# A change to a kernel

A Trainium2 kernel in Tile for eight cores. Each change is traced through the code before it is run; then its result is given, and at the end why.

## The inputs

From the reference program:

~~~python
D_MODEL = 2048
BATCH = 1
SEQ = 256
DEPTH = 1
GRID_W = 64
N_MEM = 256
HEAD_DIM = 128
NA_HEADS = 8
NA_WIN_ROWS = 8
NA_WIN_COLS = 16
SG_GROUPS = 4
SG_CHUNK = 128
MEM_HEADS = 4
D_NA = NA_HEADS * HEAD_DIM
D_SG = SG_GROUPS * HEAD_DIM
D_MEM = MEM_HEADS * HEAD_DIM
D_MIX = D_NA + D_SG + D_MEM
D_IN = 3 * D_NA + 2 * D_SG + D_MEM
D_FF = 5632
EPS = 1e-6
NEG_INF = -1e30
kernel_name = "hybrid_natten_gmlp_memxattn_macaron"
_drawn_inputs = setup_float32
def setup_float32(seed: int = 0) -> dict:
    key = jax.random.key(0)
    ks = jax.random.split(key, 32)
    L = DEPTH
    def nrm(k, shape, scale):
        return jax.random.normal(k, shape, jnp.float32) * scale
    def gain(k, shape):
        return 1.0 + 0.05 * jax.random.normal(k, shape, jnp.float32)
    return {
        "x": nrm(ks[0], (BATCH, SEQ, D_MODEL), 1.0),
        "mem": nrm(ks[1], (BATCH, N_MEM, D_MODEL), 1.0),
        "ffn1_norm_pre": gain(ks[2], (L, D_MODEL)),
        "ffn1_w_gate_up": nrm(ks[3], (L, D_MODEL, 2 * D_FF), D_MODEL ** -0.5),
        "ffn1_w_down": nrm(ks[4], (L, D_FF, D_MODEL), D_FF ** -0.5),
        "ffn1_norm_post": gain(ks[5], (L, D_MODEL)),
        "mix_norm_pre": gain(ks[6], (L, D_MODEL)),
        "mem_norm": gain(ks[7], (L, D_MODEL)),
        "w_in": nrm(ks[8], (L, D_MODEL, D_IN), D_MODEL ** -0.5),
        "w_mem_kv": nrm(ks[9], (L, D_MODEL, 2 * D_MEM), D_MODEL ** -0.5),
        "na_rpb": nrm(ks[10], (L, NA_HEADS, 2 * NA_WIN_ROWS - 1, 2 * NA_WIN_COLS - 1), 0.1),
        "sg_ln_gain": gain(ks[11], (L, SG_GROUPS, HEAD_DIM)),
        "sg_ln_bias": nrm(ks[12], (L, SG_GROUPS, HEAD_DIM), 0.02),
        "sg_w_spatial": nrm(ks[13], (L, SG_GROUPS, SG_CHUNK, SG_CHUNK), SG_CHUNK ** -0.5),
        "sg_b_spatial": nrm(ks[14], (L, SG_GROUPS, SG_CHUNK), 0.02),
        "out_norm_na": gain(ks[15], (L, D_NA)),
        "out_norm_sg": gain(ks[16], (L, D_SG)),
        "out_norm_mem": gain(ks[17], (L, D_MEM)),
        "w_out": nrm(ks[18], (L, D_MIX, D_MODEL), D_MIX ** -0.5),
        "mix_norm_post": gain(ks[19], (L, D_MODEL)),
        "ffn2_norm_pre": gain(ks[20], (L, D_MODEL)),
        "ffn2_w_gate_up": nrm(ks[21], (L, D_MODEL, 2 * D_FF), D_MODEL ** -0.5),
        "ffn2_w_down": nrm(ks[22], (L, D_FF, D_MODEL), D_FF ** -0.5),
        "ffn2_norm_post": gain(ks[23], (L, D_MODEL)),
        "final_norm": gain(ks[24], (L, D_MODEL)),
    }
def setup_float32(seed=0):
    import zlib
    import numpy as np
    out = dict(_drawn_inputs(seed))
    spreads = {}
    factors = {'sg_ln_gain': 3.228,
     'sg_ln_bias': 8.0,
     'sg_b_spatial': 8.0,
     'out_norm_sg': 3.215,
     'out_norm_mem': 3.365,
     'ffn2_norm_post': 3.634}
    for name, (base, spread) in spreads.items():
        noise = np.random.default_rng([zlib.crc32(name.encode()), seed]).standard_normal(out[name].shape)
        drawn = base * np.exp(spread * noise) if base else spread * noise
        out[name] = __import__('jax').numpy.asarray(drawn.astype(out[name].dtype))
    for name, factor in factors.items():
        out[name] = (out[name] * factor).astype(out[name].dtype)
    return out
def setup_inputs():
    return {k: jnp.asarray(v).astype(jnp.bfloat16) for k, v in setup_float32(0).items()}
~~~

## The kernel

This version passes the check below.

~~~python
from concourse import bass, mybir
BF = mybir.dt.bfloat16
F32 = mybir.dt.float32
A = mybir.AluOpType
AF = mybir.ActivationFunctionType
AX = mybir.AxisListType
ALL = [list(range(8))]
D = 2048
KT = 16
EPS = 1e-6
NEG = -1e30
SCALE = 128 ** -0.5
def input_shard_spec():
    return {}
class K:
    def __init__(self, tc, ins, out):
        self.tc, self.nc, self.ins, self.out = tc, tc.nc, ins, out
    def consts(self):
        nc, cp = self.nc, self.cp
        self.ident = cp.tile([128, 128], BF, name="ident")
        nc.gpsimd.memset(self.ident[:], 0.0)
        nc.gpsimd.affine_select(out=self.ident[:], in_=self.ident[:], compare_op=A.not_equal, fill=1.0,
                                base=0, pattern=[[-1, 128]], channel_multiplier=1)
        self.flip = cp.tile([128, 128], BF, name="flip")
        nc.gpsimd.memset(self.flip[:], 0.0)
        for s in (63, 191):
            nc.gpsimd.affine_select(out=self.flip[:], in_=self.flip[:], compare_op=A.not_equal, fill=1.0,
                                    base=-s, pattern=[[1, 128]], channel_multiplier=1)
        nc.gpsimd.memset(self.flip[0:64, 64:128], 0.0)
        nc.gpsimd.memset(self.flip[64:128, 0:64], 0.0)
        self.bd = cp.tile([128, 16, 8], F32, name="bd")
        nc.gpsimd.memset(self.bd[:], 1.0 / D)
        nc.gpsimd.affine_select(out=self.bd[:], in_=self.bd[:], compare_op=A.is_ge, fill=0.0,
                                base=0, pattern=[[-8, 16], [0, 8]], channel_multiplier=1)
        nc.gpsimd.affine_select(out=self.bd[:], in_=self.bd[:], compare_op=A.is_ge, fill=0.0,
                                base=7, pattern=[[8, 16], [0, 8]], channel_multiplier=-1)
        self.mhalf = cp.tile([128, 16], F32, name="mhalf")
        nc.gpsimd.memset(self.mhalf[:], -0.5)
        self.bd16 = cp.tile([128, 16], F32, name="bd16")
        nc.gpsimd.tensor_scalar(out=self.bd16[:], in0=self.bd[:, :, 0], scalar1=D / 8.0, scalar2=None, op0=A.mult)
        self.ones128 = cp.tile([128, 128], F32, name="ones128")
        nc.gpsimd.memset(self.ones128[:], 1.0)
        self.ones = cp.tile([128, 1], BF, name="ones")
        nc.gpsimd.memset(self.ones[:], 1.0)
    def load(self, us, out, in_):
        self.loads.append((us, out, in_))
    def pull(self, us, after=None):
        while self.loads and us > 0:
            t, o, i = self.loads.pop(0)
            us -= t
            d = self.nc.sync.dma_start(out=o, in_=i)
            if after is not None:
                self.tc.add_manual_dep(d.ins, after.ins.name, mybir.DependencyInfo(
                    mybir.DependencyClass.Sync, mybir.DependencyReason.DATA), reason="load behind exchange")
                after = None
    def load_x(self):
        nc, cp, q = self.nc, self.cp, self.nc.sync
        self.rows = cp.tile([16, 128], BF, name="rows")
        self.xin = [self.xp.tile([128, D], BF, name="xin") for _ in range(2)]
        q.dma_start(out=self.xin[0][:, 0:1024], in_=self.ins["x"][0, 0:128, 0:1024])
        q.dma_start(out=self.xin[0][:, 1024:2048], in_=self.ins["x"][0, 0:128, 1024:2048])
        q.dma_start(out=self.rows[0:16, :], in_=self.ins["ffn1_norm_pre"][0].rearrange("(k f) -> k f", f=128))
    def load_x1(self):
        self.nc.sync.dma_start(out=self.xin[1][:], in_=self.ins["x"][0, 128:256, :])
    def load_small1(self):
        nc, cp, ins, pid, grp = self.nc, self.cp, self.ins, self.pid, self.grp
        q = nc.sync
        self.rows2 = cp.tile([64, 128], BF, name="rows2")
        nc.gpsimd.memset(self.rows2[:], 0.0)
        q.dma_start(out=self.rows2[0:16, :], in_=ins["mem_norm"][0].rearrange("(k f) -> k f", f=128))
        q.dma_start(out=self.rows2[32:33, :], in_=ins["out_norm_na"][0:1, bass.ds(pid * 128, 128)])
        q.dma_start(out=self.rows2[33:34, :], in_=ins["out_norm_sg"][0:1, bass.ds(grp * 128, 128)])
        q.dma_start(out=self.rows2[34:35, :], in_=ins["out_norm_mem"][0:1, bass.ds(grp * 128, 128)])
        self.xres = []
        for hf in range(2):
            t = cp.tile([128, 256], BF, name=f"xres{hf}")
            q.dma_start(out=t[:], in_=ins["x"][0, bass.ds(pid * 16 + hf * 128, 16), :].rearrange("t (c f) -> t c f", f=256))
            self.xres.append(t)
        self.g = {}
        self.load_gain("ffn1_norm_post")
        self.load_gain("mix_norm_pre")
    def load_gain(self, n):
        t = self.cp.tile([128, 256], BF, name="g_" + n)
        a = self.ins[n][0, 0:1]
        self.nc.sync.dma_start(out=t[:], in_=bass.AP(a.tensor, 0, [[0, 16], [256, 8], [1, 256]]))
        self.g[n] = t
    def load_small2(self):
        nc, cp, ins, pid, grp = self.nc, self.cp, self.ins, self.pid, self.grp
        q = nc.sync
        self.lng = cp.tile([128, 128], BF, name="lng")
        self.lnb = cp.tile([128, 128], BF, name="lnb")
        self.bsb = cp.tile([128, 128], BF, name="bsb")
        self.wsr = cp.tile([128, 128], BF, name="wsr")
        for t, n in ((self.lng, "sg_ln_gain"), (self.lnb, "sg_ln_bias"), (self.bsb, "sg_b_spatial")):
            q.dma_start(out=t[:], in_=ins[n][0, bass.ds(grp, 1), :].broadcast_to([128, 128]))
        q.dma_start(out=self.wsr[:], in_=ins["sg_w_spatial"][0, bass.ds(grp, 1), :, :].rearrange("o p q -> (o p) q"))
        self.bmr = []
        a = ins["na_rpb"][0, bass.ds(pid, 1), 0:1, 0:1]
        for hf in range(2):
            t = cp.tile([128, 4, 64], BF, name=f"bmr{hf}")
            for rr in range(2):
                r = hf * 2 + rr
                src = bass.AP(a.tensor, a.offset + ((7 - r) * 31 - 48), [[1, 64], [31, 4], [1, 64]])
                q.dma_start(out=t[rr * 64:(rr + 1) * 64], in_=src)
            self.bmr.append(t)
        for n in ("mix_norm_post", "ffn2_norm_pre", "ffn2_norm_post", "final_norm"):
            self.load_gain(n)
    def col_gains(self, rows, name):
        nc = self.nc
        n = rows.shape[0]
        ps = self.ptp.tile([128, n], BF, name="tp")
        nc.tensor.transpose(ps[:], rows[:], self.ident[0:n, 0:n])
        t = self.cp.tile([128, n], F32, name=name)
        nc.vector.tensor_copy(t[:], ps[:])
        return t
    def prep_late(self):
        nc, cp = self.nc, self.cp
        ps = self.ptp.tile([128, 128], BF, name="tp")
        nc.tensor.transpose(ps[:], self.wsr[:], self.ident[:])
        self.wsT = cp.tile([128, 128], BF, name="wsT")
        nc.scalar.copy(self.wsT[:], ps[:])
        self.bm = []
        for hf in range(2):
            psb = self.ptp.tile([128, 256], F32, name="tp")
            nc.tensor.matmul(psb[:], self.flip[:], self.bmr[hf][:].rearrange("p a b -> p (a b)"), start=True, stop=True)
            t = cp.tile([128, 4, 64], F32, name=f"bm{hf}")
            nc.scalar.copy(t[:].rearrange("p a b -> p (a b)"), psb[:])
            for rr in range(2):
                v = t[rr * 64:(rr + 1) * 64]
                nc.gpsimd.affine_select(out=v[:, :, 16:64], in_=v[:, :, 16:64], compare_op=A.is_gt, fill=NEG,
                                        base=8 - 16, pattern=[[0, 4], [-1, 48]], channel_multiplier=1)
                nc.gpsimd.affine_select(out=v[:, :, 0:48], in_=v[:, :, 0:48], compare_op=A.is_ge, fill=NEG,
                                        base=8, pattern=[[0, 4], [1, 48]], channel_multiplier=-1)
            self.bm.append(t)
    def rsqrt(self, dst, src, n=1):
        self.nc.gpsimd.tensor_tensor(out=dst, in0=src, in1=self.mhalf[:, 0:n], op=A.pow)
    def transpose_x(self, hf, xT, gcol):
        nc = self.nc
        x = self.xin[hf]
        for k4 in range(4):
            ps = self.pacc.tile([128, 4, 128], BF, name="acc")
            for kk in range(4):
                k = k4 * 4 + kk
                nc.tensor.transpose(ps[:, kk, :], x[:, k * 128:(k + 1) * 128], self.ident[:])
            o = xT[:, k4 * 4:k4 * 4 + 4, hf * 128:(hf + 1) * 128]
            if k4 % 2 == 0:
                nc.vector.tensor_tensor(out=o, in0=ps[:], in1=gcol[:, k4 * 4:k4 * 4 + 4].unsqueeze(2).broadcast_to([128, 4, 128]), op=A.mult)
            else:
                for kk in range(4):
                    k = k4 * 4 + kk
                    nc.scalar.activation(o[:, kk, :], ps[:, kk, :], AF.Copy, scale=gcol[:, k:k + 1])
    def tok_r(self, x):
        nc = self.nc
        ss = self.sm.tile([128, 4], F32, name="nss")
        for i in range(2):
            j = self.bp.tile([128, 8, 128], BF, name="part", bufs=3)
            nc.scalar.activation(j[:].rearrange("p a b -> p (a b)"), x[:, i * 1024:(i + 1) * 1024], AF.Square, accum_out=ss[:, i:i + 1])
        nc.vector.tensor_tensor(out=ss[:, 2:3], in0=ss[:, 0:1], in1=ss[:, 1:2], op=A.add)
        nc.vector.tensor_scalar(out=ss[:, 1:2], in0=ss[:, 2:3], scalar1=1.0 / D, scalar2=EPS, op0=A.mult, op1=A.add)
        self.rsqrt(ss[:, 2:3], ss[:, 1:2])
        return ss[:, 2:3]
    def bcast_r(self, r, rbc):
        nc = self.nc
        dg = self.sm.tile([128, 128], F32, name="dg")
        nc.vector.tensor_scalar(out=dg[:], in0=self.ident[:], scalar1=r, scalar2=None, op0=A.mult)
        ps = self.ptp.tile([128, 128], F32, name="tp")
        nc.tensor.matmul(ps[:], self.ones128[:], dg[:], start=True, stop=True)
        nc.vector.tensor_copy(rbc, ps[:])
    def load_gu(self, wgu_d, first):
        nc, pid = self.nc, self.pid
        wgu = self.wp.tile([128, 16, 2, 704], BF, name="wgu")
        v = wgu_d[0].rearrange("(k p) (h f) -> p k h f", p=128, h=2)
        for k in range(16):
            if first and k == 4:
                self.load_x1()
            self.load(1.04, wgu[:, k], v[:, k, :, bass.ds(pid * 704, 704)])
        return wgu
    def load_wd(self, wd_d):
        nc, pid = self.nc, self.pid
        wd = self.wp.tile([128, 6, 2048], BF, name="wd")
        for j in range(5):
            self.load(1.59, wd[:, j, :], wd_d[0, bass.ds(pid * 704 + 64 + j * 128, 128), :])
        self.load(0.8, wd[64:128, 5, :], wd_d[0, bass.ds(pid * 704, 64), :])
        return wd
    def gu(self, wgu, xk, rbc, hT, hf):
        nc = self.nc
        bank = [self.pacc.tile([128, 4, 128], F32, name="acc") for _ in range(3)]
        place = [(0, 0), (0, 1), (0, 2), (0, 3), (2, 0), (2, 1), (1, 0), (1, 1), (1, 2), (1, 3), (2, 2)]
        first, last = {0: 0, 1: 6, 2: 4}, {0: 3, 1: 9, 2: 10}
        wf = wgu[:].rearrange("p k h f -> p k (h f)")
        def mm(k, n):
            b, q = place[n]
            nc.tensor.matmul(bank[b][:, q, :], wf[:, k, n * 128:(n + 1) * 128], xk(k),
                             start=(k == 0 and first[b] == n), stop=(k == 15 and last[b] == n))
        for k in range(12):
            for n in range(11):
                mm(k, n)
            yield
        for b in (0, 2, 1):
            for k in range(12, 16):
                for n in range(11):
                    if place[n][0] == b:
                        mm(k, n)
            if b:
                yield
        tok = slice(hf * 128, hf * 128 + 128)
        t = self.sm.tile([128, 6, 128], F32, name="gt")
        t2 = self.sm.tile([128, 5, 128], F32, name="gt2")
        s = self.sm.tile([128, 6, 128], F32, name="gs")
        def scale(o, i, n):
            nc.vector.tensor_tensor(out=o, in0=i, in1=rbc.unsqueeze(1).broadcast_to([128, n, 128]), op=A.mult)
        scale(t[:, 0:4, :], bank[0][:], 4)
        scale(t[:, 4:6, :], bank[2][:, 0:2, :], 2)
        nc.scalar.activation(s[0:64, 0:5, :], t[64:128, 0:5, :], AF.Silu)
        nc.scalar.activation(s[64:128, 0:5, :], t[0:64, 1:6, :], AF.Silu)
        nc.scalar.activation(s[64:128, 5, :], t[0:64, 0, :], AF.Silu)
        scale(t2[:, 0:4, :], bank[1][:], 4)
        scale(t2[:, 4:5, :], bank[2][:, 2:3, :], 1)
        nc.vector.tensor_tensor(out=hT[:, 0:5, tok], in0=s[:, 0:5, :], in1=t2[:], op=A.mult)
        nc.vector.tensor_tensor(out=hT[64:128, 5, tok], in0=s[64:128, 5, :], in1=t[64:128, 5, :], op=A.mult)
    def down(self, wd, hT, hf, sems):
        nc, cc = self.nc, self.cc
        wv = wd[:].rearrange("p j (c i f) -> p j i c f", c=8, i=2)
        recv = self.recv[hf]
        for i in range(2):
            part = self.bp.tile([128, 8, 128], BF, name="part", bufs=3)
            for q in range(2):
                ps = self.pacc.tile([128, 512], F32, name="acc")
                for j in range(6):
                    lo = 0 if j < 5 else 64
                    nc.tensor.matmul(ps[:], hT[lo:128, j, hf * 128:(hf + 1) * 128],
                                     wv[lo:128, j, i, q * 4:(q + 1) * 4, :], start=(j == 0), stop=(j == 5))
                    if j == 2:
                        yield
                o = part[:, q * 4:(q + 1) * 4, :].rearrange("p c f -> p (c f)")
                if q == 0:
                    nc.scalar.copy(o, ps[:])
                else:
                    nc.scalar.copy(o[:, 0:256], ps[:, 0:256])
                    self.ev = nc.vector.tensor_copy(o[:, 256:512], ps[:, 256:512])
                if q == 1:
                    inc = cc.remote_dma_broadcast_einops(recv[:, :, i, :], part[:], remote_sem=sems[i],
                                                         rearrange="R (S p) c f -> S (p c) R f")
                    cc.wait_inc(sems[i], inc, acquire=[recv[:, :, i, :]])
                yield
    def row_r(self, cols, w):
        nc = self.nc
        ps = self.ptp.tile([128, 1], F32, name="tp")
        for n, c in enumerate(cols):
            nc.tensor.matmul(ps[:], self.bd[:].rearrange("p a b -> p (a b)"), c, start=(n == 0), stop=(n == len(cols) - 1))
        t = self.sm.tile([128, 2], F32, name="rr", bufs=2)
        nc.vector.tensor_scalar(out=t[:, 0:1], in0=ps[:], scalar1=w ** -2, scalar2=EPS * w ** -2, op0=A.mult, op1=A.add)
        self.rsqrt(t[:, 1:2], t[:, 0:1])
        return t[:, 1:2]
    def pre_res(self, hres, gnext):
        t = self.cp.tile([128, 256], F32, name="hresg", bufs=2)
        self.nc.gpsimd.tensor_tensor(out=t[:], in0=hres[:], in1=gnext[:], op=A.mult)
        return t
    def chain(self, src, gpost, gnext, hres, hresg, w, sems, dst, rdst, keep, final):
        nc, cc = self.nc, self.cc
        ss = self.sm.tile([128, 4], F32, name="css", bufs=2)
        fg = self.sm.tile([128, 256], F32, name="fg", bufs=2)
        kind, f = src
        for i in range(2):
            sl = slice(i * 128, i * 128 + 128)
            if kind == "sum":
                ps = self.pacc.tile([128, 128], F32, name="acc")
                for r in range(8):
                    nc.tensor.matmul(ps[:], self.ident[:], f[:, r, i, :], start=(r == 0), stop=(r == 7))
                fi = ps[:]
            else:
                fi = f[:, sl]
            junk = self.sm.tile([128, 256], BF, name="junkc", bufs=2)
            nc.scalar.activation(junk[:, sl], fi, AF.Square, accum_out=ss[:, i:i + 1])
            nc.vector.tensor_tensor(out=fg[:, sl], in0=fi, in1=gpost[:, sl], op=A.mult)
        yield
        fgp = self.sm.tile([128, 256], F32, name="fgp", bufs=2)
        nc.vector.tensor_tensor(out=fgp[:], in0=fg[:], in1=gnext[:], op=A.mult)
        r = self.row_r([ss[:, 0:1], ss[:, 1:2]], w)
        h = self.cp.tile([128, 256], F32, name=keep, bufs=2)
        if final:
            hg = self.sm.tile([128, 256], F32, name="s", bufs=2)
        else:
            hg = self.sm.tile([128, 256], BF, name="hg", bufs=2)
        if not final:
            nc.vector.scalar_tensor_tensor(out=hg[:], in0=fgp[:], scalar=r, in1=hresg[:], op0=A.mult, op1=A.add)
        nc.vector.scalar_tensor_tensor(out=h[:], in0=fg[:], scalar=r, in1=hres[:], op0=A.mult, op1=A.add)
        if final:
            nc.vector.scalar_tensor_tensor(out=hg[:], in0=fgp[:], scalar=r, in1=hresg[:], op0=A.mult, op1=A.add)
        junk = self.sm.tile([128, 256], BF, name="junkc", bufs=2)
        yield
        if final:
            nc.scalar.activation(junk[:], h[:], AF.Square, accum_out=ss[:, 2:3])
            r2 = self.row_r([ss[:, 2:3]], 1.0)
            o = self.bp.tile([128, 256], BF, name="fin", bufs=2)
            nc.vector.tensor_scalar(out=o[:], in0=hg[:], scalar1=r2, scalar2=None, op0=A.mult)
            inc = cc.remote_dma_broadcast_einops(dst[:], o[:], remote_sem=sems[0], repeat="R p f -> S p R f")
            cc.wait_inc(sems[0], inc, acquire=[dst[:]])
            yield
            return
        snd = self.bp.tile([128, 16, 8, 2], BF, name="snd", bufs=2)
        for i in range(2):
            ps = self.ptp.tile([128, 16, 8], BF, name="tp")
            nc.tensor.transpose(ps[:].rearrange("p t c -> p (t c)"), hg[:, i * 128:(i + 1) * 128], self.ident[:])
            if i == 0:
                nc.scalar.copy(snd[:, :, :, i], ps[:])
            else:
                self.ev = nc.vector.tensor_copy(snd[:, :, :, i], ps[:])
        inc = cc.remote_dma_broadcast_einops(dst[:], snd[:].rearrange("p t c i -> p (t c i)"), remote_sem=sems[0],
                                             repeat="R p f -> S p R f")
        cc.wait_inc(sems[0], inc, acquire=[dst[:]])
        nc.scalar.activation(junk[:], h[:], AF.Square, accum_out=ss[:, 2:3])
        yield
        r2 = self.row_r([ss[:, 2:3]], 1.0)
        m16 = self.sm.tile([128, 16], F32, name="m16", bufs=2)
        nc.vector.tensor_scalar(out=m16[:], in0=self.bd16[:], scalar1=r2, scalar2=None, op0=A.mult)
        yield
        ps = self.ptp.tile([128, 16], F32, name="tp")
        nc.tensor.matmul(ps[:], self.ones128[:], m16[:], start=True, stop=True)
        r16 = self.bp.tile([128, 16], F32, name="r16", bufs=2)
        nc.vector.tensor_copy(r16[:], ps[:])
        inc = cc.remote_dma_broadcast_einops(rdst, r16[:], remote_sem=sems[1], repeat="R p f -> S p R f")
        cc.wait_inc(sems[1], inc, acquire=[rdst])
        self.hout = h
        yield
    def load_mixer(self, parts):
        nc, pid, grp = self.nc, self.pid, self.grp
        w = self.ins["w_in"][0].rearrange("(k p) f -> p k f", p=128)
        if 0 in parts:
            self.win = self.wp.tile([128, 6, 16, 128], BF, name="win")
        offs = (pid * 128, pid * 128 + 1024, pid * 128 + 2048, grp * 128 + 3072, grp * 128 + 3584, grp * 128 + 4096)
        for s in parts:
            for k in (0, 8):
                self.load(1.46, self.win[:, s, k:k + 8], w[:, k:k + 8, bass.ds(offs[s], 128)])
    def load_mem(self):
        nc, grp = self.nc, self.grp
        wk = self.ins["w_mem_kv"][0].rearrange("(k p) f -> p k f", p=128)
        self.memx = []
        for hf in range(2):
            t = self.xp.tile([128, D], BF, name="xin")
            self.load(1.57, t[:], self.ins["mem"][0, hf * 128:(hf + 1) * 128, :])
            self.memx.append(t)
    def load_wkv(self):
        nc, grp = self.nc, self.grp
        wk = self.ins["w_mem_kv"][0].rearrange("(k p) f -> p k f", p=128)
        self.wkv = self.wp.tile([128, 2, 16, 128], BF, name="wkv")
        for s, off in enumerate((grp * 128, grp * 128 + 512)):
            for k in (0, 8):
                self.load(1.46, self.wkv[:, s, k:k + 8], wk[:, k:k + 8, bass.ds(off, 128)])
    def load_wout(self):
        nc, pid = self.nc, self.pid
        w = self.ins["w_out"][0].rearrange("(k p) f -> p k f", p=128)
        self.wout = self.wp.tile([128, 16, 256], BF, name="wout")
        for k in range(0, 16, 8):
            self.load(1.57, self.wout[:, k:k + 8], w[:, k:k + 8, bass.ds(pid * 256, 256)])
    def mem_norm(self):
        for hf in range(2):
            r = self.tok_r(self.memx[hf])
            self.nc.vector.tensor_scalar(out=self.memx[hf][:], in0=self.memx[hf][:], scalar1=r, scalar2=None, op0=A.mult)
    def mem_T(self):
        nc = self.nc
        self.memT = self.bp.tile([128, 16, 256], BF, name="xT")
        for hf in range(2):
            x = self.memx[hf]
            for k4 in range(4):
                ps = self.ptp.tile([128, 4, 128], BF, name="tp")
                for kk in range(4):
                    k = k4 * 4 + kk
                    nc.tensor.transpose(ps[:, kk, :], x[:, k * 128:(k + 1) * 128], self.ident[:])
                o = self.memT[:, k4 * 4:k4 * 4 + 4, hf * 128:(hf + 1) * 128]
                nc.vector.tensor_tensor(out=o, in0=ps[:], in1=self.gcol2[:, k4 * 4:k4 * 4 + 4].unsqueeze(2).broadcast_to([128, 4, 128]), op=A.mult)
                yield
    def mem_kv(self):
        nc = self.nc
        memT = self.memT
        self.kmT = self.cp.tile([128, 256], BF, name="kmT")
        self.vm = self.cp.tile([128, 2, 128], BF, name="vm")
        ps = self.pacc.tile([128, 256], F32, name="acc")
        for k in range(16):
            nc.tensor.matmul(ps[:], self.wkv[:, 0, k, :], memT[:, k, :], start=(k == 0), stop=(k == 15))
            if k % 4 == 3:
                yield
        nc.scalar.copy(self.kmT[:], ps[:])
        ps = self.pacc.tile([128, 2, 128], F32, name="acc")
        for m in range(2):
            for k in range(16):
                nc.tensor.matmul(ps[:, m, :], memT[:, k, m * 128:(m + 1) * 128], self.wkv[:, 1, k, :],
                                 start=(k == 0), stop=(k == 15))
                if k % 8 == 7:
                    yield
        nc.scalar.copy(self.vm[:], ps[:])
    def proj_na(self, hf):
        nc = self.nc
        xk = self.xn1[:, hf].rearrange("p r (t k) -> p k (r t)", k=16)
        rb = self.rn1[:, hf].rearrange("p r t -> p (r t)")
        ps = self.pacc.tile([128, 2, 128], F32, name="acc")
        for s in range(2):
            for k in range(16):
                nc.tensor.matmul(ps[:, s, :], self.win[:, s, k, :], xk[:, k, :], start=(k == 0), stop=(k == 15))
                if k % 8 == 7:
                    yield
        nc.vector.tensor_tensor(out=self.qkv[:, 0:2, hf, :], in0=ps[:], in1=rb.unsqueeze(1).broadcast_to([128, 2, 128]), op=A.mult)
        ps = self.pacc.tile([128, 128], F32, name="acc")
        for k in range(16):
            nc.tensor.matmul(ps[:], xk[:, k, :], self.win[:, 2, k, :], start=(k == 0), stop=(k == 15))
            if k == 7:
                yield
        nc.scalar.copy(self.qkv[:, 2, hf, :], ps[:])
        yield
    def select_unit(self):
        nc = self.nc
        self.xsel = self.bp.tile([128, 16, 256], BF, name="xT")[:, 0:8].rearrange("p a b -> p (a b)")
        nc.vector.tensor_copy(self.xsel[:], self.xn1[:, bass.ds(self.half, 1)].rearrange("p o r f -> p (o r f)"))
        self.rsel = self.sm.tile([128, 128], F32, name="rsel")
        nc.vector.tensor_copy(self.rsel[:], self.rn1[:, bass.ds(self.half, 1)].rearrange("p o r t -> p (o r t)"))
        self.rcol = self.sm.tile([128, 1], F32, name="rcol")
        j = self.sm.tile([128, 128], F32, name="dg")
        nc.vector.tensor_tensor_reduce(out=j[:], in0=self.rsel[:], in1=self.ident[:], scale=1.0, scalar=0.0,
                                       op0=A.mult, op1=A.add, accum_out=self.rcol[:])
    def proj_unit(self):
        nc = self.nc
        xk = self.xsel.rearrange("p (r t k) -> p k (r t)", k=16, r=8)
        ps = self.pacc.tile([128, 128], F32, name="acc")
        for k in range(16):
            nc.tensor.matmul(ps[:], self.win[:, 5, k, :], xk[:, k, :], start=(k == 0), stop=(k == 15))
            if k == 7:
                yield
        self.qm = self.sm.tile([128, 128], BF, name="qm")
        nc.vector.tensor_tensor(out=self.qm[:], in0=ps[:], in1=self.rsel[:], op=A.mult)
        yield
        self.gs = self.sm.tile([128, 6, 128], F32, name="gs")
        self.uv = self.gs[:, 4:6].rearrange("p a b -> p (a b)")
        ps = self.pacc.tile([128, 128], F32, name="acc")
        for k in range(16):
            nc.tensor.matmul(ps[:], xk[:, k, :], self.win[:, 4, k, :], start=(k == 0), stop=(k == 15))
            if k == 7:
                yield
        nc.scalar.activation(self.uv[:, 128:256], ps[:], AF.Copy, scale=self.rcol[:])
        yield
        ps = self.pacc.tile([128, 128], F32, name="acc")
        for k in range(16):
            nc.tensor.matmul(ps[:], self.win[:, 3, k, :], xk[:, k, :], start=(k == 0), stop=(k == 15))
            if k == 7:
                yield
        nc.vector.tensor_tensor(out=self.uv[:, 0:128], in0=ps[:], in1=self.rsel[:], op=A.mult)
        yield
    def attn(self, slot):
        nc = self.nc
        ps = self.pacc.tile([128, 256], F32, name="acc")
        s = self.sm.tile([128, 256], F32, name="s", bufs=2)
        if slot < 2:
            nc.tensor.matmul(ps[:], self.qkv[:, 0, slot, :], self.qkv[:, 1].rearrange("p a b -> p (a b)"), start=True, stop=True)
            nc.vector.scalar_tensor_tensor(out=s[:], in0=ps[:], scalar=SCALE, in1=self.bm[slot][:].rearrange("p a b -> p (a b)"),
                                           op0=A.mult, op1=A.add)
            v, gcol, src = self.qkv[:, 2], 32, s
        else:
            nc.tensor.matmul(ps[:], self.qm[:], self.kmT[:], start=True, stop=True)
            v, gcol, src = self.vm[:], 34, ps
        st = self.sm.tile([128, 4], F32, name="st", bufs=2)
        nc.vector.tensor_reduce(out=st[:, 0:1], in_=src[:], axis=AX.X, op=A.max, negate=True)
        sc = 1.0
        if slot == 3:
            nc.vector.tensor_scalar(out=st[:, 0:1], in0=st[:, 0:1], scalar1=SCALE, scalar2=None, op0=A.mult)
            sc = SCALE
        p = self.sm.tile([128, 256], BF, name="p", bufs=2)
        nc.scalar.activation(p[:], src[:], AF.Exp, bias=st[:, 0:1], scale=sc, accum_out=st[:, 1:2])
        nc.vector.reciprocal(st[:, 2:3], st[:, 1:2])
        pn = self.sm.tile([128, 256], BF, name="pn", bufs=2)
        if slot < 2:
            nc.vector.scalar_tensor_tensor(out=pn[:], in0=p[:], scalar=st[:, 2:3], in1=self.rn1[:].rearrange("p h r t -> p (h r t)"),
                                           op0=A.mult, op1=A.mult)
        else:
            nc.vector.tensor_scalar(out=pn[:], in0=p[:], scalar1=st[:, 2:3], scalar2=None, op0=A.mult)
        yield
        pst = self.ptp.tile([128, 2, 128], BF, name="tp")
        for m in range(2):
            nc.tensor.transpose(pst[:, m, :], pn[:, m * 128:(m + 1) * 128], self.ident[:])
        pT = self.sm.tile([128, 2, 128], BF, name="pT", bufs=2)
        nc.vector.tensor_copy(pT[:], pst[:])
        yield
        ps = self.pacc.tile([128, 128], F32, name="acc")
        for m in range(2):
            nc.tensor.matmul(ps[:], v[:, m, :], pT[:, m, :], start=(m == 0), stop=(m == 1))
        yield from self.emit_y(ps[:], gcol, slot)
    def emit_y(self, yT, gcol, slot):
        nc, cc = self.nc, self.cc
        self.evy = nc.vector.tensor_scalar(out=self.ysend[:, slot, :], in0=yT, scalar1=self.gcol2[:, gcol:gcol + 1], scalar2=None, op0=A.mult)
        sem = self.sem_y[slot]
        inc = cc.remote_dma_broadcast_einops(self.yall[:, :, slot, :], self.ysend[:, slot, :], remote_sem=sem,
                                             repeat="R p f -> S p R f")
        cc.wait_inc(sem, inc, acquire=[self.yall[:, :, slot, :]])
        sq = self.sm.tile([128, 128], BF, name="sq", bufs=2)
        nc.scalar.activation(sq[:], yT, AF.Square)
        yield
        ps = self.ptp.tile([128, 1], F32, name="tp")
        nc.tensor.matmul(ps[:], sq[:], self.ones[:], start=True, stop=True)
        nc.vector.tensor_copy(self.sst[:, slot:slot + 1], ps[:])
        yield
    def spatial(self):
        nc = self.nc
        x = self.uv
        c0 = (2 / 3.141592653589793) ** 0.5
        tt = self.sm.tile([128, 6, 128], F32, name="gt")
        a, b, c = [tt[:, 2 * n:2 * n + 2].rearrange("p a b -> p (a b)") for n in range(3)]
        nc.scalar.activation(a, x, AF.Square)
        nc.vector.tensor_scalar(out=b, in0=a, scalar1=c0 * 0.044715, scalar2=c0, op0=A.mult, op1=A.add)
        nc.vector.tensor_tensor(out=c, in0=b, in1=x, op=A.mult)
        th, y2 = [self.gs[:, 2 * n:2 * n + 2].rearrange("p a b -> p (a b)") for n in range(2)]
        nc.scalar.activation(th, c, AF.Tanh)
        nc.vector.scalar_tensor_tensor(out=y2, in0=th, scalar=1.0, in1=x, op0=A.add, op1=A.mult)
        bs = self.sm.tile([128, 6], F32, name="bs")
        nc.vector.bn_stats(bs[:], y2[:, 128:256])
        mv = self.sm.tile([128, 4], F32, name="mv")
        nc.vector.bn_aggr(mv[:, 0:2], bs[:])
        nc.vector.tensor_scalar(out=mv[:, 2:3], in0=mv[:, 1:2], scalar1=4 * EPS, scalar2=None, op0=A.add)
        self.rsqrt(mv[:, 3:4], mv[:, 2:3])
        v1 = self.sm.tile([128, 128], F32, name="v1")
        nc.vector.tensor_scalar(out=v1[:], in0=y2[:, 128:256], scalar1=mv[:, 0:1], scalar2=mv[:, 3:4], op0=A.subtract, op1=A.mult)
        v2 = self.sm.tile([128, 128], F32, name="v2")
        nc.vector.tensor_tensor(out=v2[:], in0=v1[:], in1=self.lng[:], op=A.mult)
        vn = self.sm.tile([128, 128], BF, name="vn")
        nc.vector.tensor_tensor(out=vn[:], in0=v2[:], in1=self.lnb[:], op=A.add)
        yield
        psm = self.pacc.tile([128, 128], F32, name="acc")
        nc.tensor.matmul(psm[:], vn[:], self.wsT[:], start=True, stop=True)
        mx = self.sm.tile([128, 128], F32, name="v1")
        nc.vector.tensor_tensor(out=mx[:], in0=psm[:], in1=self.bsb[:], op=A.add)
        ysg = self.sm.tile([128, 128], F32, name="v2")
        nc.vector.scalar_tensor_tensor(out=ysg[:], in0=mx[:], scalar=0.5, in1=y2[:, 0:128], op0=A.mult, op1=A.mult)
        yield from self.emit_y(ysg[:], 33, 2)
    def send_ss(self):
        nc, cc = self.nc, self.cc
        inc = cc.remote_dma_broadcast_einops(self.ssall[:], self.sst[:], remote_sem=self.sem_ss, repeat="R p f -> S p R f")
        cc.wait_inc(self.sem_ss, inc, acquire=[self.ssall[:]])
    def branch_r(self, hf):
        nc = self.nc
        t = self.sm.tile([128, 8], F32, name=f"br{hf}")
        v = self.ssall[:].rearrange("p (g n) s -> p s n g", n=2)
        nc.vector.tensor_reduce(out=t[:, 0:1], in_=self.ssall[:, :, hf], axis=AX.X, op=A.add)
        nc.vector.tensor_reduce(out=t[:, 1:3], in_=v[:, 2:4, hf, :], axis=AX.X, op=A.add)
        nc.vector.tensor_scalar(out=t[:, 3:4], in0=t[:, 0:1], scalar1=1.0 / 1024, scalar2=EPS, op0=A.mult, op1=A.add)
        nc.vector.tensor_scalar(out=t[:, 4:6], in0=t[:, 1:3], scalar1=1.0 / 512, scalar2=EPS, op0=A.mult, op1=A.add)
        r = self.sm.tile([128, 3], F32, name=f"brr{hf}")
        self.rsqrt(r[:], t[:, 3:6], 3)
        return r
    def out_half(self, hf, r, sem):
        nc, cc = self.nc, self.cc
        ps0 = self.pacc.tile([128, 256], F32, name="acc")
        ps1 = self.pacc.tile([128, 256], F32, name="acc")
        ps2 = self.pacc.tile([128, 256], F32, name="acc")
        for h in range(8):
            nc.tensor.matmul(ps0[:], self.yall[:, h, hf, :], self.wout[:, h, :], start=(h == 0), stop=(h == 7))
        for b in range(2):
            o = ps1[:] if b == 0 else ps2[:]
            for g in range(4):
                nc.tensor.matmul(o, self.yall[:, 2 * g + hf, 2 + b, :], self.wout[:, 8 + 4 * b + g, :], start=(g == 0), stop=(g == 3))
        t0 = self.sm.tile([128, 256], F32, name="s", bufs=2)
        nc.scalar.activation(t0[:], ps0[:], AF.Copy, scale=r[:, 0:1])
        t1 = self.sm.tile([128, 256], F32, name="s", bufs=2)
        nc.vector.scalar_tensor_tensor(out=t1[:], in0=ps1[:], scalar=r[:, 1:2], in1=t0[:], op0=A.mult, op1=A.add)
        o = self.bp.tile([128, 256], BF, name="osnd")
        self.evo = nc.vector.scalar_tensor_tensor(out=o[:], in0=ps2[:], scalar=r[:, 2:3], in1=t1[:], op0=A.mult, op1=A.add)
        dst = self.orecv[hf]
        inc = cc.remote_dma_broadcast_einops(dst[:], o[:], remote_sem=sem, rearrange="R (S p) f -> S (p R) f")
        cc.wait_inc(sem, inc, acquire=[dst[:]])
        yield
    def store(self, hf):
        for r in range(8):
            self.nc.sync.dma_start(out=self.out[0, hf * 128 + r * 16:hf * 128 + r * 16 + 16, :].rearrange("t (c f) -> t c f", c=8),
                                   in_=self.gat[hf][:, r, :])
    def run(self):
        nc, tc, ins, cc = self.nc, self.tc, self.ins, self.cc
        pid = nc.partition_id()
        self.pid = pid
        self.grp = pid // 2
        self.half = pid % 2
        with tc.manual_schedule():
            self.body()
    def body(self):
        nc, tc, ins, cc = self.nc, self.tc, self.ins, self.cc
        s = iter(cc.sems)
        sem_d = [[next(s), next(s)] for _ in range(4)]
        sem_c = [[next(s), next(s)] for _ in range(6)]
        self.sem_y = [next(s) for _ in range(4)]
        self.sem_ss = next(s)
        sem_o = [next(s), next(s)]
        self.loads = []
        nc.scalar.preload_act_table_set("silu_and_others")
        self.load_x()
        self.consts()
        wgu1 = self.load_gu(ins["ffn1_w_gate_up"], True)
        self.pull(99)
        self.load_small1()
        wd1 = self.load_wd(ins["ffn1_w_down"])
        self.load_mem()
        gcol = self.col_gains(self.rows, "gcol")
        xT = self.bp.tile([128, 16, 256], BF, name="xT")
        self.transpose_x(0, xT, gcol)
        rx = self.cp.tile([128, 2, 128], F32, name="rx")
        hT = self.bp.tile([128, 6, 256], BF, name="hT")
        ga = self.gu(wgu1, lambda k: xT[:, k, 0:128], rx[:, 0], hT, 0)
        gb = self.gu(wgu1, lambda k: xT[:, k, 128:256], rx[:, 1], hT, 1)
        take(ga, 6)
        self.transpose_x(1, xT, gcol)
        take(ga, 2)
        for hf in range(2):
            self.bcast_r(self.tok_r(self.xin[hf]), rx[:, hf])
        self.pull(99)
        self.load_wkv()
        self.load_mixer((0, 1, 2))
        self.load_mixer((5, 4, 3))
        self.load_wout()
        take(ga)
        take(gb, 6)
        self.load_small2()
        self.gcol2 = self.col_gains(self.rows2, "gcol2")
        self.mem_norm()
        hres = self.xres
        hresg = [self.pre_res(hres[hf], self.g["mix_norm_pre"]) for hf in range(2)]
        take(gb, 6)
        def ch1(hf):
            return self.chain(("sum", self.recv[hf]), self.g["ffn1_norm_post"], self.g["mix_norm_pre"], hres[hf], hresg[hf], 0.5,
                              sem_c[hf], self.xn1[:, hf], self.rn1[:, hf], "h1", False)
        da, db, ca, cb = self.down(wd1, hT, 0, sem_d[0]), self.down(wd1, hT, 1, sem_d[1]), ch1(0), ch1(1)
        take(da, 4)
        self.pull(2.5, self.ev)
        take(da)
        self.pull(3, self.ev)
        take(gb)
        take(ca, 1)
        self.prep_late()
        wgu2 = self.load_gu(ins["ffn2_w_gate_up"], False)
        nc.scalar.preload_act_table_set("exp_and_others")
        self.qkv = self.cp.tile([128, 3, 2, 128], BF, name="qkv")
        self.ysend = self.bp.tile([128, 4, 128], BF, name="ysend")
        self.sst = self.bp.tile([128, 4], F32, name="sst")
        mt = self.mem_T()
        mk = self.mem_kv()
        take(ca, 1)
        take(mt, 2)
        take(ca, 1)
        self.pull(4, self.ev)
        take(db, 1)
        take(ca, 1)
        take(db, 1)
        take(ca)
        h1a = self.hout
        take(db, 2)
        self.pull(2.5, self.ev)
        take(db)
        self.pull(3, self.ev)
        wd2 = self.load_wd(ins["ffn2_w_down"])
        take(mt)
        take(cb, 1)
        take(mk, 1)
        take(cb, 1)
        take(mk, 2)
        take(cb, 1)
        self.pull(6, self.ev)
        take(mk, 1)
        take(cb, 1)
        take(mk, 1)
        take(cb)
        h1b = self.hout
        hs = [h1a, h1b]
        take(mk)
        take(self.proj_na(0))
        take(self.proj_na(1))
        self.select_unit()
        na0, na1 = self.attn(0), self.attn(1)
        pu = self.proj_unit()
        take(na0, 1)
        take(na1, 1)
        take(pu, 3)
        take(na0, 1)
        take(pu, 1)
        take(na1, 1)
        take(na0, 1)
        self.pull(6, self.evy)
        take(pu, 2)
        mm = self.attn(3)
        take(mm, 1)
        take(na1, 1)
        take(na0)
        take(na1)
        take(pu)
        sp = self.spatial()
        take(sp, 1)
        take(mm)
        take(sp)
        self.send_ss()
        self.pull(4, self.evy)
        nc.scalar.preload_act_table_set("silu_and_others")
        hresg = [self.pre_res(hs[hf], self.g["ffn2_norm_pre"]) for hf in range(2)]
        r = [self.branch_r(hf) for hf in range(2)]
        def ch2(hf):
            return self.chain(("sb", self.orecv[hf]), self.g["mix_norm_post"], self.g["ffn2_norm_pre"], hs[hf], hresg[hf], 1.0,
                              sem_c[2 + hf], self.xn2[hf], self.rn2[:, hf], "h2", False)
        take(self.out_half(0, r[0], sem_o[0]))
        take(self.out_half(1, r[1], sem_o[1]))
        self.pull(2, self.evo)
        ca, cb = ch2(0), ch2(1)
        take(ca, 2)
        take(cb, 1)
        take(ca, 1)
        take(cb, 1)
        take(ca, 1)
        take(cb, 1)
        self.pull(99, self.ev)
        take(ca)
        h2a = self.hout
        hT2 = self.bp.tile([128, 6, 256], BF, name="hT")
        xk = [x[:].rearrange("p r (t k) -> p k (r t)", k=16) for x in self.xn2]
        ga, gb = [self.gu(wgu2, lambda k, hf=hf: xk[hf][:, k, :], self.rn2[:, hf].rearrange("p r t -> p (r t)"), hT2, hf) for hf in range(2)]
        take(ga, 1)
        take(cb, 1)
        take(ga, 1)
        take(cb)
        h2 = [h2a, self.hout]
        hresg = [self.pre_res(h2[hf], self.g["final_norm"]) for hf in range(2)]
        take(ga)
        take(gb)
        def ch3(hf):
            return self.chain(("sum", self.recv[hf]), self.g["ffn2_norm_post"], self.g["final_norm"], h2[hf], hresg[hf], 0.5,
                              sem_c[4 + hf], self.gat[hf], None, "h1", True)
        take(self.down(wd2, hT2, 0, sem_d[2]))
        db, ca = self.down(wd2, hT2, 1, sem_d[3]), ch3(0)
        take(db, 4)
        take(ca, 1)
        take(db, 1)
        take(ca, 1)
        take(db, 1)
        take(ca)
        take(db)
        self.store(0)
        take(ch3(1))
        self.store(1)
def take(gen, n=10 ** 9):
    for _ in range(n):
        if next(gen, gen) is gen:
            return
def kernel(tc, ins, outs):
    k = K(tc, ins, outs[0])
    with tc.sbuf_pool(name="cp", bufs=1) as k.cp, tc.sbuf_pool(name="wp", bufs=1) as k.wp, \
            tc.sbuf_pool(name="xp", bufs=2) as k.xp, tc.sbuf_pool(name="bp", bufs=1) as k.bp, \
            tc.sbuf_pool(name="sm", bufs=1) as k.sm, tc.sbuf_pool(name="rp", bufs=1) as rp, \
            tc.psum_pool(name="pacc", bufs=6) as k.pacc, tc.psum_pool(name="ptp", bufs=2) as k.ptp:
        k.recv = [rp.tile([128, 8, 2, 128], BF, name=f"recv{i}") for i in range(2)]
        k.xn1 = rp.tile([128, 2, 8, 256], BF, name="xn1")
        k.xn2 = [k.xn1[:, 0], k.xn1[:, 1]]
        k.rn1 = rp.tile([128, 2, 8, 16], F32, name="rn1")
        k.rn2 = rp.tile([128, 2, 8, 16], F32, name="rn2")
        k.yall = rp.tile([128, 8, 4, 128], BF, name="yall")
        k.ssall = rp.tile([128, 8, 4], F32, name="ssall")
        k.orecv = [rp.tile([128, 256], BF, name=f"orecv{i}") for i in range(2)]
        yf = k.yall[:].rearrange("p r s f -> p (r s f)")
        k.gat = [yf[:, i * 2048:(i + 1) * 2048].rearrange("p (r f) -> p r f", r=8) for i in range(2)]
        outs_ = [t[:] for t in (*k.recv, k.xn1, k.rn1, k.rn2, k.yall, k.ssall, *k.orecv)]
        with tc.collective(replica_groups=ALL, shared_outs=outs_, sems=28) as k.cc:
            k.run()
~~~

## The check

Each version is built for the chip and then run in the instruction-level simulator with its race detector on. The run must end, and the outputs must be finite and agree with the reference within bounds. A version can fail by a data race, a semaphore race, a deadlock, NaN or inf, wrong values, a read of memory that it has not written, or a refusal by the build. The simulator fills memory that was never written with NaN and refuses most reads of bytes that still belong to an earlier tile. Tile gives a tile its slot at its first write; tiles of one tag take their slots in the order in which the code first writes them, while other ready work may be reordered; a deadlock over slots is found when the kernel is built.

## Change 1, to the kernel above

~~~diff
--- before.py
+++ after.py
@@ -53,6 +53,9 @@
                 self.tc.add_manual_dep(d.ins, after.ins.name, mybir.DependencyInfo(
                     mybir.DependencyClass.Sync, mybir.DependencyReason.DATA), reason="load behind exchange")
                 after = None
+    def pull_all(self, tile):
+        n = max([i + 1 for i, (_, o, _) in enumerate(self.loads) if o.tensor is tile[:].tensor], default=0)
+        self.pull(sum(l[0] for l in self.loads[:n]) - 0.01 if n else 0)
     def load_x(self):
         nc, cp, q = self.nc, self.cp, self.nc.sync
         self.rows = cp.tile([16, 128], BF, name="rows")
@@ -60,6 +63,7 @@
         q.dma_start(out=self.xin[0][:, 0:1024], in_=self.ins["x"][0, 0:128, 0:1024])
         q.dma_start(out=self.xin[0][:, 1024:2048], in_=self.ins["x"][0, 0:128, 1024:2048])
         q.dma_start(out=self.rows[0:16, :], in_=self.ins["ffn1_norm_pre"][0].rearrange("(k f) -> k f", f=128))
+        self.load_x1()
     def load_x1(self):
         self.nc.sync.dma_start(out=self.xin[1][:], in_=self.ins["x"][0, 128:256, :])
     def load_small1(self):
@@ -151,7 +155,7 @@
                     nc.scalar.activation(o[:, kk, :], ps[:, kk, :], AF.Copy, scale=gcol[:, k:k + 1])
     def tok_r(self, x):
         nc = self.nc
-        ss = self.sm.tile([128, 4], F32, name="nss")
+        ss = self.sm.tile([128, 4], F32, name="nss", bufs=2)
         for i in range(2):
             j = self.bp.tile([128, 8, 128], BF, name="part", bufs=3)
             nc.scalar.activation(j[:].rearrange("p a b -> p (a b)"), x[:, i * 1024:(i + 1) * 1024], AF.Square, accum_out=ss[:, i:i + 1])
@@ -171,8 +175,6 @@
         wgu = self.wp.tile([128, 16, 2, 704], BF, name="wgu")
         v = wgu_d[0].rearrange("(k p) (h f) -> p k h f", p=128, h=2)
         for k in range(16):
-            if first and k == 4:
-                self.load_x1()
             self.load(1.04, wgu[:, k], v[:, k, :, bass.ds(pid * 704, 704)])
         return wgu
     def load_wd(self, wd_d):
@@ -248,7 +250,7 @@
         ps = self.ptp.tile([128, 1], F32, name="tp")
         for n, c in enumerate(cols):
             nc.tensor.matmul(ps[:], self.bd[:].rearrange("p a b -> p (a b)"), c, start=(n == 0), stop=(n == len(cols) - 1))
-        t = self.sm.tile([128, 2], F32, name="rr", bufs=2)
+        t = self.sm.tile([128, 2], F32, name="rr", bufs=4)
         nc.vector.tensor_scalar(out=t[:, 0:1], in0=ps[:], scalar1=w ** -2, scalar2=EPS * w ** -2, op0=A.mult, op1=A.add)
         self.rsqrt(t[:, 1:2], t[:, 0:1])
         return t[:, 1:2]
@@ -330,8 +332,8 @@
             self.win = self.wp.tile([128, 6, 16, 128], BF, name="win")
         offs = (pid * 128, pid * 128 + 1024, pid * 128 + 2048, grp * 128 + 3072, grp * 128 + 3584, grp * 128 + 4096)
         for s in parts:
-            for k in (0, 8):
-                self.load(1.46, self.win[:, s, k:k + 8], w[:, k:k + 8, bass.ds(offs[s], 128)])
+            for k in range(0, 16, 4):
+                self.load(0.73, self.win[:, s, k:k + 4], w[:, k:k + 4, bass.ds(offs[s], 128)])
     def load_mem(self):
         nc, grp = self.nc, self.grp
         wk = self.ins["w_mem_kv"][0].rearrange("(k p) f -> p k f", p=128)
@@ -345,8 +347,8 @@
         wk = self.ins["w_mem_kv"][0].rearrange("(k p) f -> p k f", p=128)
         self.wkv = self.wp.tile([128, 2, 16, 128], BF, name="wkv")
         for s, off in enumerate((grp * 128, grp * 128 + 512)):
-            for k in (0, 8):
-                self.load(1.46, self.wkv[:, s, k:k + 8], wk[:, k:k + 8, bass.ds(off, 128)])
+            for k in range(0, 16, 4):
+                self.load(0.73, self.wkv[:, s, k:k + 4], wk[:, k:k + 4, bass.ds(off, 128)])
     def load_wout(self):
         nc, pid = self.nc, self.pid
         w = self.ins["w_out"][0].rearrange("(k p) f -> p k f", p=128)
@@ -565,9 +567,8 @@
         cc.wait_inc(sem, inc, acquire=[dst[:]])
         yield
     def store(self, hf):
-        for r in range(8):
-            self.nc.sync.dma_start(out=self.out[0, hf * 128 + r * 16:hf * 128 + r * 16 + 16, :].rearrange("t (c f) -> t c f", c=8),
-                                   in_=self.gat[hf][:, r, :])
+        v = self.out[0, hf * 128:hf * 128 + 128, :].rearrange("(r t) (c f) -> (t c) r f", r=8, c=8)
+        self.nc.sync.dma_start(out=v, in_=self.gat[hf][:])
     def run(self):
         nc, tc, ins, cc = self.nc, self.tc, self.ins, self.cc
         pid = nc.partition_id()
@@ -589,84 +590,87 @@
         self.load_x()
         self.consts()
         wgu1 = self.load_gu(ins["ffn1_w_gate_up"], True)
+        wd1 = self.load_wd(ins["ffn1_w_down"])
         self.pull(99)
-        self.load_small1()
-        wd1 = self.load_wd(ins["ffn1_w_down"])
-        self.load_mem()
         gcol = self.col_gains(self.rows, "gcol")
         xT = self.bp.tile([128, 16, 256], BF, name="xT")
         self.transpose_x(0, xT, gcol)
+        self.transpose_x(1, xT, gcol)
         rx = self.cp.tile([128, 2, 128], F32, name="rx")
         hT = self.bp.tile([128, 6, 256], BF, name="hT")
         ga = self.gu(wgu1, lambda k: xT[:, k, 0:128], rx[:, 0], hT, 0)
         gb = self.gu(wgu1, lambda k: xT[:, k, 128:256], rx[:, 1], hT, 1)
-        take(ga, 6)
-        self.transpose_x(1, xT, gcol)
-        take(ga, 2)
-        for hf in range(2):
-            self.bcast_r(self.tok_r(self.xin[hf]), rx[:, hf])
-        self.pull(99)
+        rr = [self.tok_r(self.xin[hf]) for hf in range(2)]
+        for k in range(12):
+            take(ga, 1)
+            take(gb, 1)
+            if k in (7, 9):
+                self.bcast_r(rr[k // 9], rx[:, k // 9])
+        self.load_small1()
+        self.load_mixer((0, 1, 2))
+        self.pull(2.0)
+        self.load_mem()
         self.load_wkv()
-        self.load_mixer((0, 1, 2))
         self.load_mixer((5, 4, 3))
         self.load_wout()
         take(ga)
-        take(gb, 6)
-        self.load_small2()
-        self.gcol2 = self.col_gains(self.rows2, "gcol2")
-        self.mem_norm()
+        take(gb)
+        wgu2 = self.load_gu(ins["ffn2_w_gate_up"], False)
+        nc.scalar.preload_act_table_set("exp_and_others")
         hres = self.xres
         hresg = [self.pre_res(hres[hf], self.g["mix_norm_pre"]) for hf in range(2)]
-        take(gb, 6)
         def ch1(hf):
             return self.chain(("sum", self.recv[hf]), self.g["ffn1_norm_post"], self.g["mix_norm_pre"], hres[hf], hresg[hf], 0.5,
                               sem_c[hf], self.xn1[:, hf], self.rn1[:, hf], "h1", False)
         da, db, ca, cb = self.down(wd1, hT, 0, sem_d[0]), self.down(wd1, hT, 1, sem_d[1]), ch1(0), ch1(1)
-        take(da, 4)
-        self.pull(2.5, self.ev)
-        take(da)
-        self.pull(3, self.ev)
-        take(gb)
-        take(ca, 1)
-        self.prep_late()
-        wgu2 = self.load_gu(ins["ffn2_w_gate_up"], False)
-        nc.scalar.preload_act_table_set("exp_and_others")
         self.qkv = self.cp.tile([128, 3, 2, 128], BF, name="qkv")
         self.ysend = self.bp.tile([128, 4, 128], BF, name="ysend")
         self.sst = self.bp.tile([128, 4], F32, name="sst")
-        mt = self.mem_T()
-        mk = self.mem_kv()
+        take(da, 4)
+        self.pull(2.6, self.ev)
+        take(da)
+        self.pull(2.6, self.ev)
+        take(db, 3)
         take(ca, 1)
-        take(mt, 2)
+        take(db, 1)
+        self.pull(1.4, self.ev)
         take(ca, 1)
-        self.pull(4, self.ev)
+        take(db, 1)
+        take(ca, 1)
+        self.pull(1.4, self.ev)
         take(db, 1)
         take(ca, 1)
         take(db, 1)
         take(ca)
         h1a = self.hout
-        take(db, 2)
-        self.pull(2.5, self.ev)
         take(db)
-        self.pull(3, self.ev)
+        self.pull(3.6, self.ev)
         wd2 = self.load_wd(ins["ffn2_w_down"])
-        take(mt)
+        pa = self.proj_na(0)
         take(cb, 1)
-        take(mk, 1)
+        take(pa, 1)
         take(cb, 1)
-        take(mk, 2)
+        take(pa, 2)
         take(cb, 1)
         self.pull(6, self.ev)
-        take(mk, 1)
+        self.load_small2()
+        take(pa, 1)
         take(cb, 1)
-        take(mk, 1)
+        take(pa, 1)
         take(cb)
         h1b = self.hout
+        take(pa)
+        self.gcol2 = self.col_gains(self.rows2, "gcol2")
+        self.pull_all(self.memx[1])
+        self.mem_norm()
+        take(self.mem_T())
         hs = [h1a, h1b]
-        take(mk)
-        take(self.proj_na(0))
         take(self.proj_na(1))
         self.select_unit()
+        self.prep_late()
+        self.pull_all(self.wkv)
+        take(self.mem_kv())
+        self.pull_all(self.win)
         na0, na1 = self.attn(0), self.attn(1)
         pu = self.proj_unit()
         take(na0, 1)
@@ -696,6 +700,7 @@
         def ch2(hf):
             return self.chain(("sb", self.orecv[hf]), self.g["mix_norm_post"], self.g["ffn2_norm_pre"], hs[hf], hresg[hf], 1.0,
                               sem_c[2 + hf], self.xn2[hf], self.rn2[:, hf], "h2", False)
+        self.pull_all(self.wout)
         take(self.out_half(0, r[0], sem_o[0]))
         take(self.out_half(1, r[1], sem_o[1]))
         self.pull(2, self.evo)
@@ -712,6 +717,7 @@
         hT2 = self.bp.tile([128, 6, 256], BF, name="hT")
         xk = [x[:].rearrange("p r (t k) -> p k (r t)", k=16) for x in self.xn2]
         ga, gb = [self.gu(wgu2, lambda k, hf=hf: xk[hf][:, k, :], self.rn2[:, hf].rearrange("p r t -> p (r t)"), hT2, hf) for hf in range(2)]
+        self.pull_all(wgu2)
         take(ga, 1)
         take(cb, 1)
         take(ga, 1)
~~~

### Trace

1. Hunks in order.
- `pull_all(tile)`: issues queued loads up to the last one into `tile`.
- `load_x` now calls `load_x1`, and `load_gu` no longer does; touches `xin[1]`.
- Tag `nss` gets 2 slots, tag `rr` 4.
- `win` and `wkv` loads are cut into four chunks of 4 k at cost 0.73.
- `store`: one DMA per half through a new DRAM view of `out`, source `gat[hf]`.
- `body`, FFN1: `wd1` queued earlier, `ga` and `gb` interleaved, `bcast_r` at k = 7, 9; tags `acc`, `tp`, `xT`, `part`.
- `body`, middle: new pull budgets; `load_small2`, `mem_norm`, `mem_T`, `prep_late`, `mem_kv` moved later; `wgu2` queued earlier.
- `pull_all` before `out_half` and before FFN2.

2. `pull_all`. The budget is the sum of the first n costs less 0.01. After n−1 pops it is the last cost less 0.01, still positive; pop n makes it −0.01. Exactly n loads are issued. The match `o.tensor is tile[:].tensor` depends on object identity in code that is left out. Step 5 counts what depends on it.

3. Does the FFN1 interleave exhaust `acc` (6 slots)? At k = 0, `ga` first writes banks 0, 2, 1 of its list and `gb` three more: six of six. Until `take(ga)` the only other PSUM users are `bcast_r` and `col_gains`, on `tp` (2 slots). The eight `acc` tiles of `transpose_x(0)` and `transpose_x(1)` come earlier, and their readers need only `gcol` and the single `xT` slot, so they release. `da`'s first `ps` is traced after `take(ga)`, whose `scale` calls read all three banks. No cycle forms.
`rr[0]` is read at k = 7 (7 // 9 = 0) and `rr[1]` at k = 9 (9 // 9 = 1). Both `nss` tiles are live at once, and `bufs=2` holds them. `rx[:, hf]` is read only in the tail of `gu`, after both writes. `gt`, `gt2`, `gs` have one slot each, and `ga`'s tail is traced whole before `gb`'s.

4. `xT` tag, one slot: `xT` (last read in `gb`), then `memT` (read by `mem_kv`), then `xsel`. The new order is `take(self.mem_T())`, `proj_na(1)`, `self.select_unit()`, `prep_late`, `take(self.mem_kv())`.
`select_unit` writes `self.xsel = self.bp.tile([128, 16, 256], BF, name="xT")` by a VectorE copy. That copy needs the slot of `memT`, which frees only after the last matmul of `mem_kv`, now traced later. Is this a cycle?
- `mem_kv` runs on TensorE and ScalarE. Its matmuls need `wkv`, `memT` and two `acc` slots.
- Ahead of it on TensorE lie `prep_late`'s transpose and two `flip` matmuls. The third `tp` tile waits for `nc.scalar.copy(self.wsT[:], ps[:])`, a ScalarE instruction. Earlier `tp` tiles from `mem_T` are read by VectorE work traced before `select_unit`.
- The `acc` tiles of `proj_na(1)` are read by `tensor_tensor` and `scalar.copy`, both before the `xsel` copy.
- The `wkv` loads issued by `pull_all` carry no `after`. Ahead of them on the sync queue are loads gated on `self.ev` of `cb`, and `memx` loads whose `xin` slots were released in FFN1.

Nothing in `mem_kv` waits on VectorE work behind the `xsel` copy, so even in strict program order the copy stalls and then runs. Tag order `memT`, `xsel` matches the first writes. How `manual_schedule` treats a tile whose release is traced later is left out. No cycle is shown.

5. Load queue after the first `pull(99)`: win s0–2 (12 × 0.73), mem (2 × 1.57), wkv (8), win s5, 4, 3 (12), wout (2), wgu2 (16), later wd2 (6).
- `pull(2.0)`: 1.27, 0.54, −0.19, three loads.
- 2.6: four loads (total 7). 2.6: four more (11).
- 1.4: win 12 leaves 0.67, then `memx[0]`. 1.4: `memx[1]`.
- 3.6: five wkv loads. 6: three wkv leave 3.81, then six win loads (s5 whole, half of s4).

`proj_na(0)` starts after 3.6 and reads s0–2, all issued. `memx` and `wkv` are issued before their `pull_all`. Only `pull_all(self.win)` has work, six loads, before `proj_unit` reads s5, s4, s3. Then `pull(6)`: wout twice leaves 2.86, and three wgu2 loads follow. `pull(4)` issues four, `pull(2)` two, `pull(99)` the rest with wd2, before FFN2.
`wgu2` needs the `wgu` slot, free after `gb`; `wd2` needs `wd`, free after `db`. Both are first written long after.

6. Moved writers. `load_small1` writes `rows2`, `xres` and two gains before `pre_res` and `ch1`. `load_small2` writes `wsr`, `bmr`, `lng` before `prep_late`, and `bm` precedes `attn(0)`. `gcol2` precedes `mem_T`. `ca`'s first step reads `recv[0]` after `take(da)` with both `wait_inc`; `cb` follows `take(db)`. `pa` reads `xn1[:, 0]` and `rn1[:, 0]` after `take(ca)`. `down` has 8 yields; `db` takes 3+1+1+1+1 = 7 and then the rest. Semaphore use is unchanged. Silu in `gb` precedes the `exp_and_others` preload.

7. `store`. New view: `self.out[0, hf*128:hf*128+128, :].rearrange("(r t) (c f) -> (t c) r f", r=8, c=8)`. The row dimension 128 splits into r = 8 (step 16 × 2048 = 32768) and t = 16 (step 2048). The column dimension 2048 splits into c = 8 (step 256) and f = 256 (step 1). Can `(t c)` merge into one dimension, although t and c come from different input dimensions? The step of t is 2048 = 8 × 256, the count of c times its step, so the merged dimension is [256, 128]. The pattern is [[256,128],[32768,8],[1,256]], shape [128, 8, 256], equal to `gat[hf]`.
By hand for hf = 0:
- p = 0, r = 0: offset 0, row 0.
- p = 9, r = 3: 2304 + 98304 = 100608, row 49, column 256. The old code gives row 3·16 + 1 = 49, c = 1, the same.
- p = 127, r = 7, f = 255: 32512 + 229376 + 255 = 262143, the last element of the half.

Each element is named once. The SBUF side takes partitions from dim 0 only. Each engine gets 8 partitions × 8 runs of 512 B, far under 65,535 descriptors. The read follows `cc.wait_inc(sems[0], inc, acquire=[dst[:]])` on the whole `gat[hf]`. Whether `rearrange` accepts this merge rests on code that is left out; the strides permit it.

8. Cross-core reuse. `recv`, `xn1` and `yall` are rewritten in later phases, whose order is unchanged. `proj_na(1)` and `select_unit` read `xn1` before `send_ss`, on which every `ch2` write depends through `branch_r`. Space grows by tens of bytes per partition.

9. Weighing. No fault follows from the printed lines. Open points, in order met: a build refusal at the `(t c)` merge, a slot deadlock on `xT` under `manual_schedule`, and the identity match in `pull_all(self.win)`. The riskiest new access is the `xsel` copy into `memT`'s slot; `nc.scalar.copy(self.wsT[:], ps[:])` keeps TensorE's path to `mem_kv` free of VectorE and closes it. The forecast is a pass, with moderate confidence.

Verdict before the run: it passes the check (chance of passing: 57 in 100).

### Result

The version passed the check.

## Why change 1 passed

A near version deadlocked:

~~~text
concourse.bass_interp.DeadlockException: Deadlock detected!
Tile nss_273 (needed by I-275, InstActivation from kernel.py::158) is waiting for a slot of tag 'nss' (without tag= or offset=, a tile's tag is its name) of pool 'sm' (bufs=1); all of that tag's slots are held by nss_265.
If the tiles on a line above must be live at the same time, raise bufs= for their tag or give some of them another tag.
Core 0, ins I-277, InstActivation from kernel.py::158 deadlocked waiting for instruction I-275, InstActivation from kernel.py::158 to start in instruction I-277
[cut]
~~~

From that version to this one:

~~~diff
--- before.py
+++ after.py
@@ -54,4 +54,7 @@
                     mybir.DependencyClass.Sync, mybir.DependencyReason.DATA), reason="load behind exchange")
                 after = None
+    def pull_all(self, tile):
+        n = max([i + 1 for i, (_, o, _) in enumerate(self.loads) if o.tensor is tile[:].tensor], default=0)
+        self.pull(sum(l[0] for l in self.loads[:n]) - 0.01 if n else 0)
     def load_x(self):
         nc, cp, q = self.nc, self.cp, self.nc.sync
@@ -153,5 +156,5 @@
     def tok_r(self, x):
         nc = self.nc
-        ss = self.sm.tile([128, 4], F32, name="nss")
+        ss = self.sm.tile([128, 4], F32, name="nss", bufs=2)
         for i in range(2):
             j = self.bp.tile([128, 8, 128], BF, name="part", bufs=3)
@@ -248,5 +251,5 @@
         for n, c in enumerate(cols):
             nc.tensor.matmul(ps[:], self.bd[:].rearrange("p a b -> p (a b)"), c, start=(n == 0), stop=(n == len(cols) - 1))
-        t = self.sm.tile([128, 2], F32, name="rr", bufs=2)
+        t = self.sm.tile([128, 2], F32, name="rr", bufs=4)
         nc.vector.tensor_scalar(out=t[:, 0:1], in0=ps[:], scalar1=w ** -2, scalar2=EPS * w ** -2, op0=A.mult, op1=A.add)
         self.rsqrt(t[:, 1:2], t[:, 0:1])
@@ -659,4 +662,5 @@
         take(pa)
         self.gcol2 = self.col_gains(self.rows2, "gcol2")
+        self.pull_all(self.memx[1])
         self.mem_norm()
         take(self.mem_T())
@@ -665,5 +669,7 @@
         self.select_unit()
         self.prep_late()
+        self.pull_all(self.wkv)
         take(self.mem_kv())
+        self.pull_all(self.win)
         na0, na1 = self.attn(0), self.attn(1)
         pu = self.proj_unit()
@@ -695,4 +701,5 @@
             return self.chain(("sb", self.orecv[hf]), self.g["mix_norm_post"], self.g["ffn2_norm_pre"], hs[hf], hresg[hf], 1.0,
                               sem_c[2 + hf], self.xn2[hf], self.rn2[:, hf], "h2", False)
+        self.pull_all(self.wout)
         take(self.out_half(0, r[0], sem_o[0]))
         take(self.out_half(1, r[1], sem_o[1]))
@@ -711,4 +718,5 @@
         xk = [x[:].rearrange("p r (t k) -> p k (r t)", k=16) for x in self.xn2]
         ga, gb = [self.gu(wgu2, lambda k, hf=hf: xk[hf][:, k, :], self.rn2[:, hf].rearrange("p r t -> p (r t)"), hT2, hf) for hf in range(2)]
+        self.pull_all(wgu2)
         take(ga, 1)
         take(cb, 1)
~~~

The tightest place is `rr = [self.tok_r(self.xin[hf]) for hf in range(2)]`. Both calls now run before either result is used. Each returns `ss[:, 2:3]`, a view into its `nss` tile, and `bcast_r(rr[k // 9], ...)` reads these only at k = 7 and k = 9. Two `nss` tiles are therefore live together.

The rule comes from the message: a tile waits for a slot of its tag until a holder is released, and tiles live at once need that many `bufs`. With `bufs=1`, `nss_273`, needed by the Activation I-275, waits on `nss_265`. That holder's last reader is the VectorE `tensor_scalar` in `bcast_r`. It is traced after the second call's `tensor_tensor` on `ss[:, 2:3]`, which itself needs the blocked `Square`; the message does not print this cycle, so it is likely. `name="nss", bufs=2` removes it.

The earlier kernel held with one slot because `self.bcast_r(self.tok_r(self.xin[hf]), rx[:, hf])` consumed each result before the next call; `mem_norm` does likewise.

The `xT` tag also has one slot with a later-traced release, but `mem_kv` needs no VectorE work behind the `xsel` copy, so that copy only stalls.

On a chip. No chip run of this version is shown, and a pass in the simulator leaves that open.

The trace in hindsight. Step 3 decided it: "Both `nss` tiles are live at once, and `bufs=2` holds them." Step 9 ranked the `xsel` copy as riskiest instead.

Step 5 holds: `pull(6, self.ev)` issues the last three `wkv` loads and six of the twelve remaining `win` loads, which leaves six for `pull_all(self.win)`. Step 4 is false in "The `wkv` loads issued by `pull_all` carry no `after`": `pull_all(self.wkv)` issues nothing. Five `wkv` loads leave in `pull(3.6, self.ev)` and three in `pull(6, self.ev)`, and the first load of each pull is gated on `self.ev`, of `db` and of `cb` in turn. Both of those VectorE copies are traced before the `xsel` copy, so the conclusion of step 4 stands. 

Steps 2, 4 and 7 rested on left-out lines. The result settles them for the simulator: the `(t c)` merge builds, the `xT` wait releases, and the tensor match issues the last six `win` loads.

To carry over. When calls to a helper that returns a view of its pool tile are hoisted ahead of their consumers, count how many tiles of that tag are live at once and compare with `bufs`. If there are too few, check whether the holder's last reader sits behind work that needs the blocked write.
